# A change to a kernel

A Trainium2 kernel in Tile. Each change is traced through the code before it is run; then its result is given, and at the end why.

## The inputs

From the reference program:

~~~python
D_MODEL = 1024
BATCH = 1
SEQ = 128
DEPTH = 1
DEC_BATCH = 1
DEC_SEQ = 1024
PAST_LEN = 256
GRID_W = 64
EPS = 1e-6
A_HEADS = 4
A_HEAD_DIM = 128
A_WIDTH = A_HEADS * A_HEAD_DIM
CHUNK = 128
MLA_HEADS = 4
QK_NOPE = 128
QK_ROPE = 64
V_HEAD = 128
B_WIDTH = MLA_HEADS * V_HEAD
Q_RANK = 256
KV_RANK = 128
AXIS_PAIRS = QK_ROPE // 4
ROPE_THETA = 10000.0
Q_BLOCK = 128
ATTN_SCALE = 1.0 / math.sqrt(QK_NOPE + QK_ROPE)
IN_WIDTHS = (A_WIDTH, A_WIDTH, A_WIDTH, Q_RANK, KV_RANK, QK_ROPE, B_WIDTH)
IN_WIDTH = 3 * A_WIDTH + Q_RANK + KV_RANK + QK_ROPE + B_WIDTH
MIX_WIDTH = A_WIDTH + B_WIDTH
kernel_name = 'hymba_chunkmlp_mla_diffusion_step'
_drawn_inputs = setup_inputs
def setup_inputs(seed: int = 0) -> dict:
    key = jax.random.key(seed)
    ks = jax.random.split(key, 20)
    def nrm(k, shape, scale=1.0):
        return jax.random.normal(k, shape, jnp.float32) * scale
    return {
        'x_prompt': nrm(ks[0], (BATCH, SEQ, D_MODEL)),
        'x_sample': nrm(ks[1], (DEC_BATCH, DEC_SEQ, D_MODEL)),
        'cache_ckv': nrm(ks[2], (DEC_BATCH, DEPTH, PAST_LEN, KV_RANK)),
        'cache_krope': nrm(ks[3], (DEC_BATCH, DEPTH, PAST_LEN, QK_ROPE)),
        'c': nrm(ks[4], (DEC_BATCH, D_MODEL)),
        'c_ctx': nrm(ks[5], (D_MODEL,)),
        'norm_g': 1.0 + nrm(ks[6], (DEPTH, D_MODEL), 0.02),
        'w_ada': nrm(ks[7], (DEPTH, D_MODEL, 3 * D_MODEL), D_MODEL ** -0.5),
        'b_ada': nrm(ks[8], (DEPTH, 3 * D_MODEL), 0.01),
        'w_in': nrm(ks[9], (DEPTH, D_MODEL, IN_WIDTH), D_MODEL ** -0.5),
        'w_s': nrm(ks[10], (DEPTH, A_HEADS, CHUNK, CHUNK), CHUNK ** -0.5),
        'b_s': nrm(ks[11], (DEPTH, A_HEADS, CHUNK), 0.02),
        'g_v': 1.0 + nrm(ks[12], (DEPTH, A_HEADS, A_HEAD_DIM), 0.02),
        'q_norm_g': 1.0 + nrm(ks[13], (DEPTH, Q_RANK), 0.02),
        'w_uq': nrm(ks[14], (DEPTH, Q_RANK, MLA_HEADS * (QK_NOPE + QK_ROPE)), Q_RANK ** -0.5),
        'kv_norm_g': 1.0 + nrm(ks[15], (DEPTH, KV_RANK), 0.02),
        'w_ukv': nrm(ks[16], (DEPTH, KV_RANK, MLA_HEADS * (QK_NOPE + V_HEAD)), KV_RANK ** -0.5),
        'w_o': nrm(ks[17], (DEPTH, MIX_WIDTH, D_MODEL), MIX_WIDTH ** -0.5),
        'final_g': 1.0 + nrm(ks[18], (D_MODEL,), 0.02),
    }
def setup_inputs(seed=0):
    import zlib
    import numpy as np
    out = dict(_drawn_inputs(seed))
    spreads = {}
    factors = {'cache_ckv': 7.759,
     'cache_krope': 8.0,
     'norm_g': 3.154,
     'b_ada': 5.478,
     'b_s': 65.832,
     'g_v': 73.047,
     'q_norm_g': 23.493,
     'kv_norm_g': 22.283,
     'final_g': 23.186}
    for name, (base, spread) in spreads.items():
        noise = np.random.default_rng([zlib.crc32(name.encode()), seed]).standard_normal(out[name].shape)
        drawn = base * np.exp(spread * noise) if base else spread * noise
        out[name] = __import__('jax').numpy.asarray(drawn.astype(out[name].dtype))
    for name, factor in factors.items():
        out[name] = (out[name] * factor).astype(out[name].dtype)
    return out
~~~

## The kernel

This version passes the check below. Parts that the changes do not touch are left out, as marked.

~~~python
import math
from contextlib import ExitStack
import concourse.bass as bass
import concourse.tile as tile
from concourse import mybir
from concourse.masks import make_identity
from concourse._compat import with_exitstack
F32 = mybir.dt.float32
F32R = mybir.dt.float32r
BF16 = mybir.dt.bfloat16
I32 = mybir.dt.int32
AF = mybir.ActivationFunctionType
# ... lines 13 to 15 left out
P = 128
# ... lines 17 to 43 left out
class Plan:
    def __init__(self):
        self.steps, self.made, self.free, self.resources = [], {}, {}, {}
    def add(self, key, eng, cost, fn, deps=(), prio=5.0, takes=(), gives=(), lag=0.1):
        self.steps.append((prio, len(self.steps), key, eng, cost, fn, tuple(deps), takes, gives, lag))
    def run(self):
# ... lines 50 to 53 left out
        while left:
# ... lines 55 to 58 left out
            for s in left:
                _, _, key, engs, cost, fn, deps, takes, gives, lag = s
                when = [(max(self.free[e.upper()], now) + (cost[n] if len(engs) > 1 else cost), n) for n, e in enumerate(engs)]
                eng = engs[min(when)[1]]
                if self.free[eng.upper()] > now + 1e-6 or any(self.made.get(d, 1e9) > now + 1e-6 for d in deps):
# ... lines 64 to 68 left out
                if len(engs) > 1:
                    cost = cost[engs.index(eng)]
                    fn(self.engines[eng.upper()])
                else:
                    fn()
                other = {"v": "G", "G": "V"}.get(eng)
                if other and now < self.shares[other] - 1e-6:
                    r = self.shares[other] - now
                    slow, fast = (0.36, 0.67) if eng == "v" else (0.67, 0.36)
# ... lines 78 to 85 left out
                eng = eng.upper()
                if other:
                    self.shares[eng] = now + cost
                self.free[eng] = now + cost
# ... lines 90 to 93 left out
                self.log.append((now, cost, eng, key))
# ... lines 95 to 104 left out
def tile_hymba_step(ctx: ExitStack, tc: tile.TileContext, I, O):
    nc = tc.nc
    V, S, G, T = nc.vector, nc.scalar, nc.gpsimd, nc.tensor
    def opened(name, bufs=1, space=None, side=None):
        kw = dict(name=name, bufs=bufs, reuse_waits="tile")
# ... lines 110 to 118 left out
        V.tensor_tensor(lo, src, f32(hi), op=ALU.subtract)
# ... lines 120 to 138 left out
    def rsqrt(pool, v, n, tag):
        r, ops = rsqrt_ops(pool, v, n, tag)
        for op in ops:
            op()
        return r
    def rsqrt_paced(pool, ssq, n, width, tag, then):
        v = pool.tile([P, n], F32, tag=f"{tag}v", name=f"{tag}v")
        r, ops = rsqrt_ops(pool, v, n, tag)
        later(0.0, lambda: V.tensor_scalar(v, ssq, 1.0 / width, EPS, op0=ALU.mult, op1=ALU.add))
# ... lines 148 to 150 left out
    def mean_eps(pool, ssq, n, width, tag):
        v = pool.tile([P, n], F32, tag=f"{tag}v", name=f"{tag}v")
        V.tensor_scalar(v, ssq, 1.0 / width, EPS, op0=ALU.mult, op1=ALU.add)
        return v
# ... lines 155 to 161 left out
    waiting = []
    def later(dt, fn):
        waiting.append((now[0] + dt, fn))
        waiting.sort(key=lambda w: w[0])
    def catch_up(until):
        at_ = now[0]
# ... lines 168 to 171 left out
        now[0] = at_
# ... lines 173 to 185 left out
    def need(*keys):
        at_ = now[0]
# ... lines 188 to 191 left out
        now[0] = at_
# ... lines 193 to 213 left out
    c_sm, sm = opened("sm", bufs=2, side="right")
    c_pt, pst = opened("pst", bufs=2, space=PSUM)
    c_pa, psa = opened("psa", bufs=6, space=PSUM)
# ... lines 217 to 229 left out
    at = pc.tile([P, 8, 2, 2], F32, tag="at", name="at")
# ... lines 231 to 239 left out
    c_va, va = opened("va", side="left")
    c_vb, vb = opened("vb", side="left")
# ... lines 242 to 247 left out
    def slot(i, name, shape, dt=F32):
        return (va if i in ("D0", "D1") else vb).tile([P] + shape, dt, tag=i, name=name)
# ... lines 250 to 254 left out
        a, c0 = areas[t // 4, k // 4], (t % 4) * P
        return a[:, k % 4, 0, c0 : c0 + P], a[:, k % 4, 1, c0 : c0 + P]
    def h_cols(k, c0, c1):
# ... lines 258 to 260 left out
        c0, c1 = c0 % 512, (c1 - 1) % 512 + 1
        return a[:, k % 4, 0, c0:c1], a[:, k % 4, 1, c0:c1]
# ... lines 263 to 267 left out
    def load_x(t, i):
        xt[t] = slot(f"X{i}", f"x{t}", [1024])
        nc.sync.dma_start(xt[t], I["x"][t])
    def load_x_aside(t):
        c0 = 2 * P * t - 9 * P
        xt[t] = mixA[:, :, c0 : c0 + 256]
        nc.sync.dma_start(xt[t], I["x"][t].rearrange("p (h c) -> p h c", h=4))
    def x_block(t, k):
        if len(xt[t].shape) == 3:
# ... lines 277 to 279 left out
        both = w1.tile([P, 2, n], F32R, tag=f"w{k}", name=f"{pre}{k}")
        h_, l_ = both[:, 0, :], both[:, 1, :]
        pool_copy(h_, raw)
        G.tensor_tensor(l_, raw, f32(h_), op=ALU.subtract)
        return h_, l_
    def matvec(acc, chunk, cond, k0=0):
        for i, rows in enumerate(chunk):
            kk = k0 + i
            sc = cs[:, cond, kk : kk + 1]
            if kk == 0:
                V.tensor_scalar(acc, rows, sc, None, op0=ALU.mult)
            else:
                V.scalar_tensor_tensor(acc, rows, sc, acc, op0=ALU.mult, op1=ALU.add)
    def load_ada(k):
        out = []
        both = slot(f"D{k % 3}", f"ada{k}", [8, 256])
        for hf_ in range(2):
            nc.sync.dma_start(both[:, 4 * hf_ : 4 * hf_ + 4, :], I["ada_ss"][k][:, hf_ * 4 : hf_ * 4 + 4, :])
        return [both[:, i, :] for i in range(8)]
    mps, rowsb = {}, {}
    def mod_rows(k):
        mps[k] = psa.tile([P, 512], F32, tag="acc", name=f"mod{k}")
        for i in range(2):
            for j in range(4):
                kk = 4 * i + j
                T.matmul(mps[k][32 * j : 32 * j + 32, 0:256], csp[:, kk, :], ada[k][kk], start=i == 0, stop=i == 1)
    def mod_copy(k, e=None):
        rowsb[k] = vb.tile([P, 256], F32, tag="acc", name=f"rows{k}", bufs=2)
        if e is S:
            S.copy(rowsb[k], mps[k][:, 0:256])
        else:
            V.tensor_copy(rowsb[k], mps[k][:, 0:256])
    def mod_cols(k):
        for c in range(2):
            T.matmul(mps[k][:, 256 + 2 * c : 258 + 2 * c], rowsb[k][:, c * P : (c + 1) * P], sel, start=True, stop=True)
    def mod_act(k):
        S.activation(at[:, k, :, 0], mps[k][:, 256:258], AF.Identity, bias=badaT[:, k, 0:1])
        S.activation(at[:, k, :, 1], mps[k][:, 258:260], AF.Identity, bias=gbias[:, k : k + 1], scale=normg[:, k : k + 1])
    def transposes(k, ts_, ps):
        for j, t in enumerate(ts_):
            T.transpose(ps[:, j * P : (j + 1) * P], x_block(t, k), ident)
    turns = [0]
    def modulate(k, c0, c1, ps, cond, hf=None, low=None):
        w = c1 - c0
        if hf is None:
            hf = w1.tile([P, 512], F32, tag=f"hf{turns[0] % 3}", name=f"hf{k}{c0}")
            turns[0] += 1
        hi, lo = h_cols(k, c0, c1)
        S.activation(hi, ps, AF.Identity, bias=at[:, k, cond, 0:1], scale=at[:, k, cond, 1:2])
        S.activation(hf[:, :w], ps, AF.Identity, bias=at[:, k, cond, 0:1], scale=at[:, k, cond, 1:2])
        if low is None:
            lo_of(lo, hf[:, :w], hi)
        else:
            low.append(lambda: lo_of(lo, hf[:, :w], hi))
    def v_terms(k, t, acc):
        a, b = h_of(k, t)
        T.matmul(acc, a, wvh[k], start=k == 0, stop=False)
        T.matmul(acc, a, wvl[k], start=False, stop=False)
        T.matmul(acc, b, wvh[k], start=False, stop=k == NK - 1)
    ada = {}
    def load_k(k):
        if k < NK:
            ada[k] = load_ada(k)
            load_wv(k)
    kvg = mc.tile([P, P], F32, tag="kvg", name="kvg")
    vacc = {}
    xps = {}
    def square(eng, t, out):
        junk = vb.tile([P, 1024], BF16, tag="junk" if eng is S else "junkV", name=f"junk{t}")
        if len(xt[t].shape) == 3:
            junk = junk.rearrange("p (h c) -> p h c", h=4)
        if eng is S:
            S.activation(junk, xt[t], AF.Square, accum_out=out)
        else:
            V.scalar_tensor_tensor(junk, xt[t], 1.0, xt[t], op0=ALU.mult, op1=ALU.mult, accum_out=out)
    def scale_x(eng, t, r):
        if eng is S:
            S.activation(xt[t], xt[t], AF.Copy, scale=r)
        elif eng is G:
            G.tensor_scalar(xt[t], xt[t], r, 0.0, op0=ALU.mult, op1=ALU.add)
# ... lines 360 to 367 stand in the diff
        V.tensor_scalar(w, v, -0.5, None, op0=ALU.mult)
        for _ in range(3):
            V.tensor_tensor(t, w, r, op=ALU.mult)
            V.tensor_tensor(t, t, r, op=ALU.mult)
            V.scalar_tensor_tensor(r, t, 1.5, r, op0=ALU.add, op1=ALU.mult)
        return r
    def first_stats(ts_, engs):
        ssq = vb.tile([P, 3], F32, tag="ssq", name=f"ssq{ts_[0]}", bufs=2)
        for j, t in enumerate(ts_):
# ... lines 377 to 387 stand in the diff
            v_terms(k, t, vacc[t])
    engines = {mybir.EngineType.PE, mybir.EngineType.Activation, mybir.EngineType.DVE, mybir.EngineType.Pool}
    with tc.manual_schedule(engines=engines):
        warm = psa.tile([P, 512], F32, tag="acc", name="warm")
        def keep_warm(n):
            for _ in range(n):
                T.matmul(warm[:, 0:P], ident, ones, start=True, stop=True)
        def modulation(k):
            mod_rows(k)
            mod_copy(k)
            mod_cols(k)
            mod_act(k)
        keep_warm(22)
# ... lines 401 to 410 stand in the diff
        mod_rows(0)
        mod_copy(0, S)
        for j, eng in enumerate((S, V, V)):
            scale_x(eng, j, r0[:, j : j + 1])
        wvh[0], wvl[0] = split_w1(0, wvr[0], 512, "v")
        mod_cols(0)
        mod_act(0)
        h_pe(0, 2)
        ssq1 = vb.tile([P, 3], F32, tag="ssq", name="ssq3", bufs=2)
# ... lines 420 to 427 stand in the diff
        mod_copy(1, S)
        mod_cols(1)
# ... lines 430 to 436 stand in the diff
        h_ev(0, 3)
        load_k(3)
        h_pe(1, 3)
        v_block(1, (0, 1, 2))
        wvh[2], wvl[2] = split_w1(2, wvr[2], 512, "v")
# ... lines 442 to 447 stand in the diff
        for k in range(2, NK):
            load_k(k + 2)
# ... lines 450 to 457 stand in the diff
                mod_rows(k + 1)
            v_block(k - 1, (2, 3) if k > 2 else (4,))
            h_ev(k, 0)
# ... lines 461 to 467 stand in the diff
                mod_act(k + 1)
            if k == 3:
                for t in (6, 7, 8):
                    load_x_aside(t)
            if k == 5:
                ssq2 = vb.tile([P, 3], F32, tag="ssq", name="ssq6", bufs=2)
# ... lines 474 to 482 stand in the diff
    c_mb, mb = opened("mb", side="right")
    mixB = mb.tile([P, 4, NT * P], F32, tag="mixB", name="mixB")
    c_zr, zr = opened("zr", side="right")
    zraw = zr.tile([P, NT, 448], F32, tag="zraw", name="zraw")
    ssz = zr.tile([P, NT, 2], F32, tag="ssz", name="ssz")
    wsT = vc.tile([P, 4, P], F32, tag="wsT", name="wsT")
    bsb = vc.tile([P, 4, P], F32, tag="bsb", name="bsb")
    nc.sync.dma_start(wsT, I["wsT"])
    nc.sync.dma_start(bsb, I["b_s"].broadcast_to([P, 512]))
    nc.sync.dma_start(kvg, I["kv_g"].broadcast_to([P, P]))
    plan = Plan()
    plan.engines = {"V": V, "G": G, "S": S}
    step = plan.add
    MP = 3, 3, 3, 3
    MQ = 1.2, 1.2, 0.5, 0.5
    VG, COST = "vG", (0.72, 1.25)
    VG2, COST2, HIGH2 = "v", 1.25, (1.05, 1.3)
    LOWL = 0.4
    SG, HIGH = "SG", (0.62, 0.75)
    def rounded(e, out, in_):
        S.copy(out, in_) if e is S else pool_copy(out, in_)
    places, larges = [f"{n}{i}" for n in ("wr", "hf") for i in range(3)] + ["hx0"], []
    held = {}
    def place_for(key, name, shape, dt=F32):
        held[key] = larges.pop(0) if math.prod(shape) > 512 else places.pop(0)
        return w1.tile([P] + shape, dt, tag=held[key], name=name)
    def leave(*keys):
        for key in keys:
            (larges if held[key] in LARGE else places).append(held.pop(key))
    def exchange(key, deps, takes, gives, n=0):
        step(key, "X", 0.0, lambda: [places.append(larges.pop(0)) for _ in range(n)], deps, 0, takes=takes, gives=gives)
    def bank(pool, tag, name):
        return pool.tile([P, 512], F32, tag=tag, name=name)
    def rsqrt_steps(key, pool, ssq, n, width, tag, prio, deps):
        cell = {}
        def begin():
            v = pool.tile([P, n], F32, tag=f"{tag}v", name=f"{tag}v")
            V.tensor_scalar(v, ssq(), 1.0 / width, EPS, op0=ALU.mult, op1=ALU.add)
            cell["r"], cell["ops"] = rsqrt_ops(pool, v, n, tag)
        count = 3 + (2 if n == 1 else 3) * 3
        step(f"{key}.-1", "V", 0.18, begin, deps, prio)
        for i in range(count):
            step(f"{key}.{i}" if i < count - 1 else key, "V", 0.2, lambda i=i: cell["ops"][i](), [f"{key}.{i - 1}"], prio, lag=0.05)
        return cell
    def load_step(key, fn, deps, prio, cost, takes=()):
        step(key, "D", cost, fn, deps, prio, takes=takes, lag=2.2)
    def post_steps(ts_):
        n, t0 = len(ts_), ts_[0]
        def gelu(t):
            if t == t0:
                ssv[t0] = vc.tile([P, 3, 4], F32, tag="ssv", name=f"ssv{t}", bufs=2)
            gv[t] = vc.tile([P, 4, P], F32, tag="gv", name=f"gv{t}", bufs=3)
            S.activation(gv[t], vacc[t].rearrange("p (h d) -> p h d", h=4), AF.Gelu_apprx_tanh)
        def squares(t, j):
            junk = vc.tile([P, 512], BF16, tag="junk", name=f"junkv{t}")
            for h in range(4):
                S.activation(junk[:, h * P : (h + 1) * P], gv[t][:, h, :], AF.Square, accum_out=ssv[t0][:, j, h : h + 1])
        for j, t in enumerate(ts_):
            step(f"gelu{t}", "S", 0.6, lambda t=t: gelu(t), [f"v{t}"], 1, takes=("gv",), gives=("psa",), lag=0.15)
            step(f"sq{t}", "S", 1.95, lambda t=t, j=j: squares(t, j), [f"gelu{t}", *([f"gelu{t0}"] if j else [])], 1.5)
        cell = rsqrt_steps(f"rv{t0}", vc, lambda: ssv[t0][:, :n, :].rearrange("p t h -> p (t h)"), 4 * n, float(P), f"vv{n}", 0, [f"sq{t}" for t in ts_])
        def divide(j, t, eng):
            rb = cell["r"][:, 4 * j : 4 * j + 4].unsqueeze(2).broadcast_to([P, 4, P])
            eng.tensor_tensor(gv[t], gv[t], rb, op=ALU.mult)
        def mix(t):
            mps[t] = bank(pst, "t", f"mixp{t}")
            for h in range(4):
                T.matmul(mps[t][:, h * P : (h + 1) * P], gv[t][:, h, :], wsT[:, h, :], start=True, stop=True)
        def mix_out(t):
            for h in range(4):
                V.scalar_tensor_tensor(
                    mixA[:, h, t * P : (t + 1) * P], mps[t][:, h * P : (h + 1) * P], gvT[:, h : h + 1], bsb[:, h, :],
                    op0=ALU.mult, op1=ALU.add,
                )
        for j, t in enumerate(ts_):
            step(f"gv{t}", "v", 0.72, lambda t=t, j=j: divide(j, t, V), [f"rv{t0}"], 0.5)
            step(f"mp{t}", "T", 0.87, lambda t=t: mix(t), [f"gv{t}"], MIXP, takes=("pst",), gives=("gv",))
            step(f"mix{t}", "V", 1.4, lambda t=t: mix_out(t), [f"mp{t}", *(["xT7"] if t > 2 else [])], 1, gives=("pst",))
    hps = {}
    def h_steps(k, prio):
        low, cell = [], {}
        def pe():
            hps[k] = bank(pst, "t", f"h2{k}")
            transposes(k, (6, 7, 8), hps[k])
        def part(c0, c1, cond):
            hf = place_for(("hf", k, cond), f"hf2{k}{cond}", [512])
            modulate(k, c0, c1, hps[k][:, c0 - 6 * P : c1 - 6 * P], cond, hf, low)
# ... lines 570 to 577 left out
    def v_steps(k, t, prio):
        def pe():
            if k == 0:
                vacc[t] = bank(psa, "acc", f"vacc{t}")
            v_terms(k, t, vacc[t])
# ... lines 583 to 613 left out
    def z_steps(t, prio):
        def pe(k):
            if k == 0:
                zps[t] = bank(psa, "acc", f"zacc{t}")
# ... lines 618 to 622 left out
        def squares():
            j1 = sm.tile([P, 256], BF16, tag="j1", name=f"j1{t}", bufs=1)
# ... lines 625 to 635 left out
    def gate_steps(j):
# ... lines 637 to 640 left out
        def pe(i):
            if i == 0:
                cell["ps"] = bank(pst, "t", f"gps{j}")
# ... lines 644 to 652 left out
        before = [f"go{j - 1}"] if j else []
# ... lines 654 to 679 left out
        before = [order["load"] + "!"] if order["load"] else [f"wq{NK - 1}"]
# ... lines 681 to 725 left out
        before = [order["high"] + "!"] if order["high"] else []
# ... lines 727 to 733 left out
    def product_steps(ph, j, prio, deps):
        q = j // 2
        def pe(k):
            key = CHAIN[ph], j
            if ph in FIRST and k == 0:
                chain[key] = bank(psa, "acc", f"pr{ph}{j}")
# ... lines 740 to 785 left out
            step(f"u6{j}", "V", 0.72, lambda: V.tensor_tensor(uu[j], uu[j], bk(), op=ALU.add), [m], 1, gives=("psa",))
# ... lines 787 to 800 left out
            step(f"c7{j}", "V", 0.72, lambda: V.tensor_tensor(ww[j], ww[j], bk(), op=ALU.add), [m, f"c3{j}"], 1)
# ... lines 802 to 805 left out
            step(f"c4{j}", "V", 0.72, lambda: V.tensor_tensor(uu[j], uu[j], bk(), op=ALU.add), [m, f"u6{j}"], 1, gives=("psa",))
# ... lines 807 to 845 left out
    def prompt_part(ph, q, prio):
        c, y = PART[ph]
        def pe(k):
            if y == 0 and k == 0:
                pps[q, c] = bank(pst, "t", f"pps{q}{c}")
# ... lines 851 to 856 left out
    def prompt_ends(q, c):
# ... lines 858 to 860 left out
        def tr():
            pps[q, c] = bank(pst, "t", f"poT{q}{c}")
# ... lines 863 to 911 left out
    def fold_steps(i):
# ... lines 913 to 916 left out
        def pe():
            cell["ps"] = ps = bank(pst, "t", f"fold{i}")
# ... lines 919 to 963 left out
    def cq_steps(t0, n):
        cell = {}
        cols = slice(t0 * P, (t0 + n) * P)
        def pe():
            cell["ps"] = ps = bank(pst, "t", f"cqT{t0}")
# ... lines 969 to 976 left out
    def pieces(c0, c1):
        out = []
        for x, (a, b) in enumerate(((0, 512), (512, 1024), (1024, 1152))):
            lo, hi = max(a, c0), min(b, c1)
# ... lines 981 to 983 left out
    def qn_steps(c0, c1, h, prio, deps):
        cell = {}
        gc = slice(c0, c1)
        def pe():
            cell["ps"] = ps = bank(psa, "acc", f"qn{c0}{h}")
            passes3(ps[:, : c1 - c0], [(zq["wfh"][:, q, h, :], zq["wfl"][:, q, h, :], zq["cqh"][:, q, gc], zq["cql"][:, q, gc]) for q in range(2)])
        def dst(x, a, b, i):
            return sixteen[:, 4 * i + h, a:b] if x == 2 else eight["n", x][:, 4 * i + h, a:b]
        n = pieces(c0, c1)
        cost = 0.11 + 0.5 * (c1 - c0) / 512
        key = f"qn{c0}{h}"
        step(f"{key}p", "T", 6 * (0.013 + (c1 - c0) / 2400), pe, [f"fo{h // 2}1", *(f"cq{t}" for t in range(c0 // P, c1 // P, 2)), *deps], prio, takes=("psa",))
        step(f"{key}h", "S", cost + 0.1 * len(n), lambda: [S.copy(dst(x, a, b, 0), cell["ps"][:, p0:p1]) for p0, p1, x, a, b in n], [f"{key}p"], 1.5)
        step(key, "V", cost + 0.2 * len(n), lambda: [lo_of(dst(x, a, b, 1), cell["ps"][:, p0:p1], dst(x, a, b, 0)) for p0, p1, x, a, b in n], [f"{key}h"], 1.5, gives=("psa",))
    def qnp_steps(prio, deps):
        cell = {}
        def pe():
            cell["ps"] = ps = bank(psa, "acc", "qnp")
# ... lines 1002 to 1007 left out
    def qr_steps(t0, n, prio, deps):
# ... lines 1009 to 1013 left out
        def pe():
            cell["ps"] = ps = bank(psa, "acc", f"qr{t0}")
# ... lines 1016 to 1025 left out
        def turn():
            cell["r1"] = there(t0 - 4) if kept else place_for(("r1", t0), f"r1{t0}", [n, 4, 64])
            V.tensor_tensor(cell["r1"], heads4(), table(0), op=ALU.mult)
        def cross(e, i):
            if i == 0:
                cell["r2"] = place_for(("r2", t0), f"r2{t0}", [n, 4, 64])
            a, b = (slice(0, 32), slice(32, 64))[:: 1 if i == 0 else -1]
            e.tensor_tensor(cell["r2"][..., a], cell["un"][..., b], table(1)[..., a], op=ALU.mult)
        def add(e):
            e.tensor_tensor(cell["r1"], cell["r1"], cell["r2"], op=ALU.add)
            leave(("r2", t0))
        def tr(x):
            srcs = [cell["un"]] if last else [cell["r1"], cell["un"]]
            cell[x] = tp = bank(psa, "acc", f"qrT{t0 + x}")
# ... lines 1040 to 1043 left out
            if x == n - 1 and not kept:
                leave(("r1", t0))
# ... lines 1046 to 1060 left out
        if not last:
            step(f"{key}t", "V", 0.2 + 0.25 * n, turn, [f"{key}p", f"{key}c", "rt", *([f"qr{t0 - 4}T{n - 1}"] if kept else [])], QRV, takes=() if kept else ("slot",), gives=("psa",))
            step(f"{key}x", VG, half, lambda e: cross(e, 0), [f"{key}c", "rt"], QRV, takes=("r2", "slot"))
            step(f"{key}y", VG, half, lambda e: cross(e, 1), [f"{key}x!"], QRV)
            step(f"{key}z", VG, (0.2 + 0.25 * n, 0.25 + 0.45 * n), add, [f"{key}x", f"{key}y", f"{key}t"], QRV - 0.1, gives=("r2", "slot"))
# ... lines 1066 to 1071 left out
                step(f"{key}o{x}{par}", "V", 0.72, lambda x=x, par=par: V.tensor_tensor(dst(x, par, 1), src(x, par), f32(dst(x, par, 0)), op=ALU.subtract), [f"{key}h{x}{par}"], QRV,
                     gives=("psa",) if par else ())
# ... lines 1074 to 1083 left out
    def ropek_steps(t0, n):
        cell = {}
        ts_ = slice(t0, t0 + n)
        def kr(c0, c1):
            return zraw[:, ts_, 384 + c0 : 384 + c1]
        def first():
            cell["b"] = place_for(("kb", t0), f"kb{t0}", [n, 64])
            V.tensor_tensor(cell["b"][:, :, 0:32], kr(32, 64), rk[1][:, ts_, 0:32], op=ALU.mult)
            V.tensor_tensor(cell["b"][:, :, 32:64], kr(0, 32), rk[1][:, ts_, 32:64], op=ALU.mult)
        def second():
            V.tensor_tensor(kr(0, 64), kr(0, 64), rk[0][:, ts_, :], op=ALU.mult)
# ... lines 1095 to 1104 left out
    def key_steps(t0, n, kind, prio):
        cell = {}
        sl = slice(t0 * P, (t0 + n) * P)
        def pe():
            cell["ps"] = ps = bank(psa, "acc", f"kT{t0}{kind}")
# ... lines 1110 to 1161 left out
    with tc.manual_schedule(engines=engines):
        plan.resources.update(psa=1, pst=2, slot=7, large=0, tmp=0, po=0, gv=3, ga=1, raw=2, wop=2, r2=1)
# ... lines 1164 to 1171 left out
        for ts_ in ([0, 1, 2], [3, 4, 5], [6, 7], [8]):
            post_steps(ts_)
# ... lines 1174 to 1232 left out
        warm_e = sm.tile([P, 1], F32, tag="warm", name="warm_e", bufs=1)
# ... lines 1234 to 1243 left out
    c_po, pso = opened("pso", bufs=1, space=PSUM)
    c_ps, pss = opened("pss", bufs=2, space=PSUM)
# ... lines 1246 to 1248 left out
    def room_for_parts(t, name):
# ... lines 1250 to 1257 left out
        if i < 3:
            b = ap_.tile([P, 512], F32R, tag=f"pl{i}", name=f"pl{name}", bufs=1)
        return a, b
    es = {}
    s2 = pss.tile([P, 2, 256], F32, tag="s2", name="s2", bufs=1)
    def softmax(t, h, lat_, con_):
        m = sm.tile([P, 2], F32, tag="m", name=f"m{t}{h}", bufs=3)
        nb = sm.tile([P, 1], F32, tag="nb", name=f"nb{t}{h}", bufs=3)
        su = sm.tile([P, 2], F32, tag="su", name=f"su{t}{h}", bufs=3)
        rs = sm.tile([P, 1], F32, tag="rs", name=f"rs{t}{h}", bufs=3)
        e = ap_.tile([P, 1280], F32, tag="e", name=f"e{t}{h}", bufs=8)
# ... lines 1269 to 1295 left out
    def score_steps(t, h):
# ... lines 1297 to 1299 left out
        def lat(half):
            if half == 0:
                cell["s"] = pss.tile([P, 2, 512], F32, tag="s1", name=f"s1{t}{h}", bufs=2)
# ... lines 1303 to 1311 left out
    def value_steps(t):
# ... lines 1313 to 1340 left out
        def fin1():
            cell["os"] = ap_.tile([P, 512], F32, tag="os", name=f"os{t}", bufs=1)
# ... lines 1343 to 1355 left out
    def flats(a):
        cols = a.rearrange("p k s c -> p (k s c)")
        return [cols[:, n * 1024 : (n + 1) * 1024] for n in range(cols.shape[1] // 1024)]
# ... lines 1359 to 1380 left out
    def next_load():
# ... lines 1382 to 1384 left out
        if k < 4:
            raw_free[0] = False
            r = wo.tile([P, 1024], F32, tag="wor", name=f"wor{k}", bufs=1)
        else:
            r = ap_.tile([P, 1280], F32, tag="e", name=f"wor{k}", bufs=8)[:, :1024]
# ... lines 1390 to 1413 left out
    def own_steps():
# ... lines 1415 to 1423 left out
        def shift():
            e = cell["e"] = ex.tile([P, 512], F32, tag="e8", name="e8")
            m = sm.tile([P, 4], F32, tag="m8", name="m8", bufs=1)
            nb = cell["nb"] = sm.tile([P, 4], F32, tag="nb8", name="nb8", bufs=1)
            su = cell["su"] = sm.tile([P, 4], F32, tag="su8", name="su8", bufs=1)
# ... lines 1429 to 1434 left out
        def divide():
            rs = sm.tile([P, 4], F32, tag="rs8", name="rs8", bufs=1)
# ... lines 1437 to 1451 left out
        def av():
# ... lines 1453 to 1457 left out
            cell["os"] = ap_.tile([P, 512], F32, tag="os", name="os8", bufs=1)
# ... lines 1459 to 1496 left out
    with tc.manual_schedule(engines=engines):
        mh, ml, xr, wps = {}, {}, {}, {}
        tail = []
        def mix_tiles(t):
            mh[t] = flat_p[len(mh) % 2].rearrange("p (c q) -> p c q", c=8)
            ml[t] = wo.tile([P, 8, P], F32R, tag="ml", name=f"ml{t}", bufs=2)
# ... lines 1503 to 1511 left out
        def out_terms(t, ps, c0, c1, ks):
            for k in ks:
                wo_need(k)
                a, b = mh[t][:, k, :], ml[t][:, k, :]
                T.matmul(ps, a, woh[k][:, c0:c1], start=k == 0, stop=False)
                T.matmul(ps, a, wol[k][:, c0:c1], start=False, stop=False)
                T.matmul(ps, b, woh[k][:, c0:c1], start=False, stop=k == NK - 1)
# ... lines 1519 to 1538 left out
        c_pw, psw = opened("psw", bufs=5, space=PSUM)
# ... lines 1540 to 1544 left out
        def load_xr(t):
            xr[t] = ep.tile([P, 1024], F32, tag="xr", name=f"xr{t}", bufs=4)
            nc.sync.dma_start(xr[t], I["x"][t])
# ... lines 1548 to 1564 left out
    def finish(t, parts):
        y = ep.tile([P, 1024], F32, tag="y", name=f"y{t}", bufs=2)
# ... lines 1567 to 1569 left out
        for j, (ps, c0, c1) in enumerate(parts):
            V.tensor_tensor(y[:, c0:c1], ps, gt[:, c0:c1], op=ALU.mult)
            V.tensor_tensor(y[:, c0:c1], y[:, c0:c1], xr[t][:, c0:c1], op=ALU.add)
            S.activation(xr[t][:, c0:c1], y[:, c0:c1], AF.Square, accum_out=ss[:, j : j + 1])
        s1 = sm.tile([P, 1], F32, tag="fs1", name=f"fs1{t}")
        V.tensor_reduce(s1, ss[:, :n], axis=AX.X, op=ALU.add)
        v = mean_eps(sm, s1, 1, 1024.0, "f")
        r = rsqrt(sm, v, 1, "f")
        V.scalar_tensor_tensor(y, y, r, fg, op0=ALU.mult, op1=ALU.mult)
        nc.sync.dma_start(O["y"][t], y)
    def finish_last(t, parts):
        y = ep.tile([P, 1024], F32, tag="y", name=f"y{t}", bufs=2)
        z = ep.tile([P, 1024], F32, tag="xr", name=f"z{t}", bufs=4)
        gt = gate[0].rearrange("p j r -> p (j r)")
        ss = sm.tile([P, 4], F32, tag="fss", name=f"fss{t}")
        junk = sm.tile([P, 256], BF16, tag="j1", name="jf", bufs=1)
# ... lines 1586 to 1588 left out
        for j, (ps, c0, c1) in enumerate(parts):
            V.tensor_tensor(y[:, c0:c1], ps, gt[:, c0:c1], op=ALU.mult)
            V.tensor_tensor(y[:, c0:c1], y[:, c0:c1], xr[t][:, c0:c1], op=ALU.add)
            if j < n - 1:
                S.activation(xr[t][:, c0:c1], y[:, c0:c1], AF.Square, accum_out=ss[:, j : j + 1])
            else:
                V.scalar_tensor_tensor(junk[:, : c1 - c0], y[:, c0:c1], 1.0, y[:, c0:c1], op0=ALU.mult, op1=ALU.mult, accum_out=ss[:, j : j + 1])
            G.tensor_tensor(z[:, c0:c1], y[:, c0:c1], fg[:, c0:c1], op=ALU.mult)
# ... lines 1597 to 1605 left out
        V.scalar_tensor_tensor(u, r, r, v, op0=ALU.mult, op1=ALU.mult)
        V.tensor_scalar(u, u, -0.5, 1.5, op0=ALU.mult, op1=ALU.add)
        V.tensor_scalar(r, r, u, None, op0=ALU.mult)
# ... lines 1609 to 1620 left out
    for n, t in enumerate(worder):
# ... lines 1622 to 1627 left out
        for i, (c0, c1) in enumerate(LASTP if last else ((0, 512), (512, 1024))):
            ps = psw.tile([P, 512], F32, tag="w", name=f"w{t}{i}")[:, : c1 - c0]
            out_terms(t, ps, c0, c1, range(NK))
            parts.append((ps, c0, c1))
# ... lines 1632 to 1697 left out
def kernel(**inputs):
# ... lines 1699 to 1702 left out
    I = {k: nc.dram_tensor(f"in_{k}", v.shape, mybir.dt.from_np(v.dtype), kind="ExternalInput").ap() for k, v in lay.items()}
# ... lines 1704 to 1714 left out
~~~

## The check

Each version is built for the chip and then run in the instruction-level simulator with its race detector on. The run must end, and the outputs must be finite and agree with the reference within bounds. A version can fail by a data race, a semaphore race, a deadlock, NaN or inf, wrong values, a read of memory that it has not written, or a refusal by the build. The simulator fills memory that was never written with NaN and refuses most reads of bytes that still belong to an earlier tile. Tile gives a tile its slot at its first write; tiles of one tag take their slots in the order in which the code first writes them, while other ready work may be reordered; a deadlock over slots is found when the kernel is built.

## Change 1, to the kernel above

~~~diff
--- before.py
+++ after.py
@@ -360,8 +360,9 @@
         else:
             V.tensor_scalar(xt[t], xt[t], r, None, op0=ALU.mult)
     def roots(ssq, bank, name):
-        v, t, w = (bank[:, 4 * i : 4 * i + 3] for i in range(3))
-        r = vb.tile([P, 3], F32, tag="x3p", name=f"r{name}", bufs=2)
+        n = ssq.shape[1]
+        v, t, w = (bank[:, 4 * i : 4 * i + n] for i in range(3))
+        r = vb.tile([P, n], F32, tag=f"xr{name}", name=f"xr{name}")
         V.tensor_scalar(v, ssq, 1.0 / 1024.0, EPS, op0=ALU.mult, op1=ALU.add)
         V.tensor_scalar(t.bitcast(I32), v.bitcast(I32), 1, None, op0=ALU.logical_shift_right)
         V.tensor_scalar(r.bitcast(I32), t.bitcast(I32), -1, 0x5F3759DF, op0=ALU.mult, op1=ALU.add)
@@ -377,11 +378,11 @@
             square(engs[j], t, ssq[:, j : j + 1])
         return roots(ssq, vacc[4], "0")
     def h_pe(k, n):
-        ts_ = ((0, 1, 2, 3), (4, 5), (0, 1, 2), (3, 4, 5))[n]
+        ts_ = ((0, 1, 2, 3), (4, 5), (0, 1, 2), (3, 4), (5,))[n]
         xps[k, n] = pst.tile([P, 512], F32, tag="t", name=f"xT{k}{n}")
         transposes(k, ts_, xps[k, n])
     def h_ev(k, n):
-        for c0, c1, at_ in (((0, 512, 0),), ((512, 768, 0),), ((0, 384, 0),), ((384, 512, 0), (512, 768, P)))[n]:
+        for c0, c1, at_ in (((0, 512, 0),), ((512, 768, 0),), ((0, 384, 0),), ((384, 512, 0), (512, 640, P)), ((640, 768, 0),))[n]:
             modulate(k, c0, c1, xps[k, n][:, at_ : at_ + c1 - c0], 0)
     def v_block(k, ts_):
         for t in ts_:
@@ -401,10 +402,11 @@
         for t in (0, 1, 2):
             load_x(t, t)
         load_k(0)
-        for t in (3, 4, 5):
+        for t in (3, 4):
             load_x(t, t)
         load_k(1)
         load_k(2)
+        load_x(5, 5)
         for t in range(5):
             vacc[t] = psa.tile([P, 512], F32, tag="acc", name=f"vacc{t}")
         r0 = first_stats([0, 1, 2], (S, V, S))
@@ -420,8 +422,7 @@
         square(V, 3, ssq1[:, 0:1])
         h_ev(0, 2)
         square(S, 4, ssq1[:, 1:2])
-        square(V, 5, ssq1[:, 2:3])
-        r1 = roots(ssq1, vacc[3], "1")
+        r1 = roots(ssq1[:, 0:2], vacc[3], "1")
         keep_warm(W1)
         v_block(0, (0, 1, 2))
         mod_rows(1)
@@ -430,7 +431,7 @@
         mod_act(1)
         h_pe(1, 2)
         wvh[1], wvl[1] = split_w1(1, wvr[1], 512, "v")
-        for j in range(3):
+        for j in range(2):
             scale_x(V, 3 + j, r1[:, j : j + 1])
         h_ev(1, 2)
         h_pe(0, 3)
@@ -442,6 +443,7 @@
         mod_rows(2)
         mod_copy(2)
         h_ev(1, 3)
+        square(V, 5, ssq1[:, 2:3])
         v_block(0, (3, 4))
         mod_cols(2)
         mod_act(2)
@@ -450,8 +452,8 @@
             more = k + 1 < NK
             h_pe(k, 0)
             v_block(k - 1, (0,) if k > 2 else (3,))
-            h_pe(k, 1)
             if k > 2:
+                h_pe(k, 1)
                 v_block(k - 1, (1,))
             if more:
                 wvh[k + 1], wvl[k + 1] = split_w1(k + 1, wvr[k + 1], 512, "v")
@@ -461,7 +463,17 @@
             if more:
                 mod_copy(k + 1)
                 mod_cols(k + 1)
-            h_ev(k, 1)
+            if k == 2:
+                r2 = rsqrt(vb, mean_eps(vb, ssq1[:, 2:3], 1, 1024.0, "x1"), 1, "x1")
+                scale_x(V, 5, r2[:, 0:1])
+                h_pe(0, 4)
+                h_pe(2, 1)
+                h_ev(0, 4)
+                h_pe(1, 4)
+                h_ev(2, 1)
+                h_ev(1, 4)
+            else:
+                h_ev(k, 1)
             if k > 2:
                 v_block(k - 1, (4,))
             if more:
@@ -474,9 +486,9 @@
                 for j, eng in enumerate((S, V, V)):
                     square(eng, 6 + j, ssq2[:, j : j + 1])
             if k == 6:
-                r2 = rsqrt(vb, mean_eps(vb, ssq2, 3, 1024.0, "x3"), 3, "x3")
+                r3 = rsqrt(vb, mean_eps(vb, ssq2, 3, 1024.0, "x3"), 3, "x3")
                 for j, eng in enumerate((G, G, V)):
-                    scale_x(eng, 6 + j, r2[:, j : j + 1])
+                    scale_x(eng, 6 + j, r3[:, j : j + 1])
     gv, ssv = {}, {}
     closed(c_vb)
     c_vc, vc = opened("vc", side="left")
~~~

### Trace

1. Hunks in order.
- `roots`: width `n = ssq.shape[1]`; `r` moves from tag "x3p" (bufs=2) to tags "xr0" and "xr1" in `vb`.
- `h_pe`: entry 3 becomes `(3, 4)`, new entry 4 is `(5,)`; pool `pst`, tag "t", bufs=2.
- `h_ev`: entry 3 ends at column 640, new entry 4 is `(640, 768, 0)`.
- Loads: `load_x(5, 5)` moves behind `load_k(2)`; tag "X5".
- `square(V, 5, ...)` removed; `roots(ssq1[:, 0:2], vacc[3], "1")`.
- `scale_x` loop covers x3 and x4 only.
- `square(V, 5, ssq1[:, 2:3])` placed after `h_ev(1, 3)`.
- `h_pe(k, 1)` early only for `k > 2`.
- New `k == 2` block: `rsqrt` with tags "x1...", scale of x5, three `h_pe`, three `h_ev`.
- `r2` renamed `r3` at `k == 6`.

2. `roots` shapes. For "0", `ssq` is `[P, 3]`, n=3: `v, t, w` are columns 0:3, 4:7, 8:11 of `vacc[4]`. For "1", n=2: columns 0:2, 4:6, 8:10 of `vacc[3]`, `r` is `[P, 2]`. `scale_x(V, 3 + j, r1[:, j : j + 1])` reads j=0,1, in bounds. `V.tensor_tensor(t, w, r)` and `(t, t, r)` each take one PSUM input and one SBUF input, unchanged. Columns 0 and 1 of `ssq1` are written by `square(V, 3, ...)` and `square(S, 4, ...)` before `roots`. Does "xr0" clash with a tag? The later "xr" tag lives in pool `ep`, and "X0".."X5" differ in case. Each new tag holds one tile, so no slot is awaited.

3. Column coverage of h for k=0, 1, 2.
- k=0: `h_ev(0, 2)` 0:384; `h_ev(0, 3)` 384:512 from PSUM 0:128 (x3) and 512:640 from PSUM 128:256 (x4, j=1); `h_ev(0, 4)` 640:768 from PSUM 0:128 (x5, j=0).
- k=1: the same through (1,2), (1,3), (1,4).
- k=2: `h_ev(2, 0)` 0:512, `h_ev(2, 1)` 512:768 from PSUM 0:256 (x4, x5).
`h_cols(k, 640, 768)`: `640 % 512 = 128`, `767 % 512 + 1 = 256`; `h_cols(k, 512, 640)` gives 0:128. `h_of(k, 5)` uses `(5 % 4) * P = 128`, which matches. All 768 columns have a writer.

4. Does any transpose see x5 unscaled? Readers of `xt[5]` on PE: `h_pe(0, 4)`, `h_pe(2, 1)`, `h_pe(1, 4)`, then `h_pe(k, 1)` for k=3..7. `h_pe(0, 3)` and `h_pe(1, 3)` no longer include tile 5, and `if k > 2:` keeps `h_pe(2, 1)` from its early place. All follow `scale_x(V, 5, r2[:, 0:1])` in code order, and the framework tracks the read after write on the tile. `square(V, 5, ...)` precedes the scale, so the sum is over raw x, and the scale is applied once.

5. Readers of h against moved writers. `v_block(0, (3, 4))` reads columns 384:640 of k=0, written by `h_ev(0, 3)`. At k=2: `v_block(1, (3,))` and `v_block(1, (4,))` read 384:512 and 512:640 of k=1, from `h_ev(1, 3)`. At k=3: `v_block(2, (0,))`, `(1,)`, `(2, 3)`, `(4,)`; tile 4 comes from `h_ev(2, 1)` in trip 2. At k=7 nothing has moved. The printed `v_block` calls stop at tile 4; the consumer of tile 5 is among the plan's `v_steps` calls, whose lines are left out, and the plan follows this block. No printed read precedes its writer.

6. `ssq1` lifetime. Tag "ssq" has bufs=2: `ssq0`, `ssq3`, then `ssq6` first written at k=5. `ssq0` is last read in the first `roots`, `ssq3` at k=2 by `mean_eps(vb, ssq1[:, 2:3], ...)`, after column 2 is written by the moved `square`. At k=5 both slots are released. Tag "junkV": `junk5` follows `junk3`, each touched by one instruction.

7. `pst` slots, two banks. First writes and last readers in code order:
- (0,2) ev; (1,2) ev; (0,3) ev; (1,3) ev, the last before the loop.
- k=2: `h_pe(2, 0)`, `h_ev(2, 0)`, then `h_pe(0, 4)`, `h_pe(2, 1)`, `h_ev(0, 4)`, `h_pe(1, 4)`, `h_ev(2, 1)`, `h_ev(1, 4)`.
- (0,4) needs one free bank, released by `h_ev(1, 3)`. (2,1) needs `h_ev(2, 0)`, already issued. (1,4) needs `h_ev(0, 4)`, which stands one line above it.
- k=3: `h_pe(3, 0)` needs `h_ev(2, 1)`, `h_pe(3, 1)` needs `h_ev(1, 4)`; both earlier in code. k=7 repeats the passing pattern of two live tiles.
Never more than two are live, and every release precedes the allocation that needs it, so fixed queues under `manual_schedule` form no cycle. Each live tile has its own bank, and PE writes to a reused bank are gated by the release.

8. `at` operands. `h_ev(0, 4)` reads `at[:, 0, 0, :]`, `h_ev(1, 4)` `at[:, 1]`, `h_ev(2, 1)` `at[:, 2]`, written by `mod_act(0)`, `(1)`, `(2)` before the loop. `at` is one tile with a row per k and is not overwritten.

9. `hf` rotation over three tags in `w1`. Calls of `modulate` by turn: (0,2)=0, (1,2)=1, (0,3)=2,3, (1,3)=4,5, (2,0)=6, (0,4)=7, (2,1)=8, (1,4)=9; two more than before. Each `hf` is written by S and read by `lo_of` on V in the same call, so turn 7 reuses "hf1" after turn 4's reader. The later `places` list names all three tags regardless of the count. Names `hf0640`, `hf1640`, `xT04`, `xT14` are new and distinct.

10. Queue neighbours of the new work. On V at k=2: `lo_of` of `h_ev(2, 0)`, `mod_copy(3)`, then `mean_eps`, the rsqrt chain, the scale. `mod_copy(3)` needs `mod_rows(3)`, issued earlier on PE; `mod_cols(3)` precedes `h_pe(0, 4)` on PE; `mod_act(3)` comes last on S. Dependencies all point backward in code. The Trainium skill, "VectorE: DVE Perf Modes", warns that a `[P,1]` value used as the next op's scalar is read stale without a semaphore; the framework emits these waits outside critical sections, and none is opened here.

11. The DMA move. `load_x(5, 5)` now follows `load_k(2)` on `nc.sync`. `ada0..2` take "D0", "D1", "D2", one each. The body of `load_wv` is left out. Any slot wait of `wvr[2]` ends with `split_w1(0)` or `split_w1(1)`, which precede every use of x5 in code, so a delayed x5 closes no cycle. The Trainium skill, "DMA: Bandwidth & Descriptors", says completion is not in issue order; x5's readers depend on its own tile write.

12. `rsqrt` with n=1. `rsqrt_ops` is left out. `finish` calls `rsqrt(sm, v, 1, "f")` with the same helper on a `[P, 1]` tile from `mean_eps`, so the width is supported. Removing `roots` from tag "x3p" leaves no call there. Space: a few padded small tags are added in `vb`; the total cannot be formed from the printed lines.

13. Weighing. No printed line gives a race, stale read, wrong column or slot cycle. The riskiest new access is `h_pe(1, 4)` taking a third `pst` tile within trip 2; `h_ev(0, 4)` directly before it releases the bank. The residual risks are SBUF space in `vb` and tag details in unprinted helpers. The version is expected to pass.

Verdict before the run: it passes the check (chance of passing: 85 in 100).

### Result

The version passed the check.

## Why change 1 passed

A near version deadlocked:

~~~text
DeadlockException: Deadlock detected!
Tile mod3_363 (needed by I-364, InstMatmult from kernel.py::305) is waiting for a slot of tag 'acc' of pool 'psa' (bufs=6); all of that tag's slots are held by mod2_316, vacc0_170, vacc1_171, vacc2_172, vacc3_173, vacc4_174.
Tile ada6_476 (needed by I-477, InstDMACopy from kernel.py::297) is waiting for a slot of tag 'D0' of pool 'va' (bufs=1); all of that tag's slots are held by ada3_296.
If the tiles on a line above must be live at the same time, raise bufs= for their tag or give some of them another tag.
  line 1717, in kernel: with tile.TileContext(nc) as tc, tc.manual_schedule(engines=_ORDERED):
~~~

From that version to this one:

~~~diff
--- before.py
+++ after.py
@@ -465,5 +465,5 @@
                 mod_cols(k + 1)
             if k == 2:
-                r2 = roots(ssq1[:, 2:3], mps[2][:, 384:512], "2")
+                r2 = rsqrt(vb, mean_eps(vb, ssq1[:, 2:3], 1, 1024.0, "x1"), 1, "x1")
                 scale_x(V, 5, r2[:, 0:1])
                 h_pe(0, 4)
~~~

The tightest resource at `k == 2` is tag "acc" of `psa` (bufs=6). The five `vacc` tiles stay live through the loop, which leaves one slot for the `mps[k]` tiles in turn. `mod3` gets it only after the last access to `mps[2]`. In this version that access is `mod_act(2)`, before the loop, since the new statistic keeps its scratch in SBUF: `r2 = rsqrt(vb, mean_eps(vb, ssq1[:, 2:3], 1, 1024.0, "x1"), 1, "x1")`.

The near version wrote `roots(ssq1[:, 2:3], mps[2][:, 384:512], "2")`, which uses `mps[2]` as scratch on V after `mod_copy(k + 1)`. On the fixed V queue `mod_copy(3)` waits for `mod_rows(3)`, that matmul waits for the slot of `mod2`, and `mod2` is released only after `roots`, which stands behind `mod_copy(3)`. The message names the holders: I-364 waits for `mod3_363`, with `mod2_316` and five `vacc` tiles in all six slots. The wait of `ada6_476` on "D0" likely follows, because `mod_rows(3)` reads `ada3`.

The rule comes from the code and the message: a slot returns after its tile's last access, so that access must not queue behind a consumer of the tile that needs its slot. The two remaining `roots` calls borrow `vacc[4]` and `vacc[3]`, whose last access comes later anyway. The simulator pass settles nothing about the chip.

The trace in hindsight. Steps 7 and 10 carried the forecast: two live `pst` tiles, and dependencies pointing backward in code. One count is false: step 13 calls the tile of `h_pe(1, 4)` the third `pst` tile within trip 2, but it is the fourth, after (2,0), (0,4) and (2,1), as step 7 lists; it is the third only within the new `k == 2` block. The trace did not count the six "acc" slots of `psa`, where the near version deadlocked; step 10 covers that place only by implication, and step 13 ranked `pst` as the riskiest access instead.

Steps 5, 11 and 12 rested on left-out lines: the `v_steps` calls for tile 5, the body of `load_wv`, and `rsqrt_ops`. Step 12 also closed on another caller of the helper. The result settles the open doubts on space in `vb`, on tags in the unprinted helpers, and on width 1.

To carry over. When work is added late in a manually scheduled loop, count the live tiles of every tag it touches, scratch included, against `bufs`. A new access to an older tile extends its life, so check that it does not queue behind a consumer of the tile that needs its slot.
